# A change to a kernel

A Trainium2 kernel in raw Bass. Each change is traced through the code before it is run; then its result is given, and at the end why.

## The inputs

From the reference program:

~~~python
D_MODEL = 1024
BATCH = 1
SEQ = 256
DEPTH = 1
HEAD_DIM = 64
DIL_GROUPS = ((128, 1), (512, 4), (2048, 16))
N_DIL_GROUPS = 3
A_HEADS_PER_GROUP = 4
A_HEADS = N_DIL_GROUPS * A_HEADS_PER_GROUP
A_WIDTH = A_HEADS * HEAD_DIM
A_OUT = A_HEADS_PER_GROUP * HEAD_DIM
SB_HEADS = 8
SB_WIDTH = SB_HEADS * HEAD_DIM
BLOCK = 128
ROPE_THETA = 10000.0
MEM_LEN = 256
X_HEADS = 4
X_HEAD_DIM = 128
X_WIDTH = X_HEADS * X_HEAD_DIM
D_FF = ((8 * D_MODEL // 3 + 127) // 128) * 128
CONV_WIDTH = 3
EPS = 1e-6
IN_COLS = 3 * A_WIDTH + 3 * SB_WIDTH + 2 * D_MODEL
DEPTH_2 = 2
CHUNK = 64
D_POOL = D_MODEL // 4
POOL_WINDOWS = (2, 4, 8, 16)
N_POOL_GROUPS = len(POOL_WINDOWS)
POOL_GROUP = D_POOL // N_POOL_GROUPS
D_GMLP = 3 * D_MODEL // 8
GMLP_HEADS = 4
GMLP_HEAD_DIM = D_GMLP // GMLP_HEADS
GMLP_BLOCK = 128
D_CONV = D_MODEL - D_POOL - D_GMLP
CONV_WIDTH_2 = 31
D_MIX = D_POOL + D_GMLP + D_CONV
D_IN = D_POOL + 2 * D_GMLP + 2 * D_CONV
D_FF_2 = 2816
N_EXPERTS = 8
TOP_K = 2
def setup_inputs(seed=0):
    out = dict(first_inputs(seed))
    for name, value in second_inputs(seed + 1).items():
        if name != "x":
            out[name + "_2"] = value
    return out
def setup_inputs(seed=0):
    import zlib
    import numpy as np
    out = dict(_drawn_inputs(seed))
    spreads = {}
    factors = {'b_gate': 8.0,
     'ln_x_g': 4.219,
     'ln_mem_g': 7.967,
     'ln_ffn_g': 6.452,
     'conv_b': 8.0,
     'gm_norm_g_2': 3.542,
     'conv_ln_b_2': 3.648,
     'conv_pw_b_2': 2.989}
    for name, (base, spread) in spreads.items():
        noise = np.random.default_rng([zlib.crc32(name.encode()), seed]).standard_normal(out[name].shape)
        drawn = base * np.exp(spread * noise) if base else spread * noise
        out[name] = __import__('jax').numpy.asarray(drawn.astype(out[name].dtype))
    for name, factor in factors.items():
        out[name] = (out[name] * factor).astype(out[name].dtype)
    return out
~~~

## The kernel

This version passes the check below. Parts that the changes do not touch are left out, as marked.

~~~python
from contextlib import ExitStack
import numpy as np
import concourse.bass as bass
from concourse import mybir
F = mybir.dt.float32
FR = mybir.dt.float32r
I32 = mybir.dt.int32
ALU = mybir.AluOpType
ACT = mybir.ActivationFunctionType
AX = mybir.AxisListType.X
CAP = 128
NEG = -1.0e30
# ... lines 13 to 60 left out
        for to in range(256):
# ... lines 62 to 85 left out
    def op(self, fn, *waits, inc=True):
        self.wait(*waits)
        if inc:
            self.n += 1
            self.items.append(lambda e: fn(e).then_inc(self.sem, 1))
        else:
            self.items.append(fn)
        return (self.sem, self.n)
# ... lines 94 to 111 left out
class Banks:
    def __init__(self, banks):
        self.aps, self.free, self.order, self.at = banks, [[] for _ in banks], list(range(len(banks))), 0
    def use(self, order):
        self.order, self.at = list(order), 0
# ... lines 117 to 120 left out
def program(nc, x, mem, consts, w, out, cap):
    ctx = ExitStack()
    with ctx:
        def sem(name):
            return ctx.enter_context(nc.semaphore(name))
        def at(name, shape, off, dt=F):
            n = int(np.prod(shape[1:])) * 4
            assert off + n <= nc.sbuf_usable_end, (name, off, n)
            return nc.alloc_sbuf_tensor_at(name, shape, dt, offset=off)
        arena = nc.sbuf_bytes_remaining() if callable(nc.sbuf_bytes_remaining) else nc.sbuf_bytes_remaining
        base = nc.sbuf_usable_end - arena
        base += -base % 32
        KB = 1024
        splitH = [at(f"splitH{i}", [128, 2048], base + 16 * KB * i, FR) for i in range(3)]
        splitL = [at(f"splitL{i}", [128, 2048], base + 16 * KB * i + 8 * KB, FR) for i in range(3)]
        b0 = base + 48 * KB
        raw = [at(f"raw{i}", [128, 2048], b0 + 8 * KB * i) for i in range(5)]
        splitH.append(at("splitH3", [128, 2048], b0 + 24 * KB, FR))
        splitL.append(at("splitL3", [128, 2048], b0 + 32 * KB, FR))
        b0 += 40 * KB
# ... lines 141 to 146 stand in the diff
        cb = at("cb", [128, 256], b0)
        prm = at("prm", [128, 512], b0 + KB)
        sm = at("sm", [128, 256], b0 + 3 * KB)
        ph = b0 + 4 * KB
        ident, ones = cb[:, 0:128], cb[:, 128:256]
        banks = [ctx.enter_context(nc.psum_tensor(f"bank{i}", [128, 512], F)) for i in range(8)]
        ps = Banks(banks)
        pe, act, dve, pool, sp = (Queue(sem(n)) for n in ("s_pe", "s_act", "s_dve", "s_pool", "s_sp"))
        engines = [pe, act, dve, pool]
        def fence():
            toks = [q.now() for q in engines]
            for q in engines:
                q.wait(*[t for t in toks if t[1]])
            return [t for t in toks if t[1]]
        small = [Count(sem(f"s_small{i}")) for i in range(60)]
# ... lines 162 to 246 left out
        class Weights:
            def __init__(self, between):
# ... lines 249 to 254 left out
                self.ready = {}
# ... lines 256 to 296 left out
            def split_half(self, q):
# ... lines 298 to 300 left out
                a = act.op(lambda e: e.activation(h[:, o], r[:, o], ACT.Copy), landed)
                d = dve.op(lambda e: e.tensor_tensor(l[:, o], r[:, o], h[:, o].bitcast(F), ALU.subtract), a, landed)
                self.halves[q] = [a, d]
                if q == 1:
                    self.user[0] = 0
                    self.ready[0] = self.halves[0] + self.halves[1]
                    self.slots[s] = (r, self.slots[s][1], self.ready[0])
# ... lines 308 to 312 left out
            def begin_split(self):
# ... lines 314 to 324 left out
                a = act.op(lambda e: e.activation(h[:, 0:size], r[:, 0:size], ACT.Copy), self.landed[n], over)
                def residual():
# ... lines 327 to 329 left out
                    self.ready[n] = [a, d]
# ... lines 331 to 338 left out
            def take(self, key, depth=None):
# ... lines 340 to 349 left out
                return v[0], v[1], self.ready[n], n
# ... lines 351 to 362 left out
            return e.matmul(o, ll, rh, start=False, stop=stop)
        def chunks_of(product, kcs, by, ready, *waits):
            if by is None or not pe.news([by[b] for _, b in kcs]):
                def f(e):
                    for q, (a, b) in enumerate(kcs):
                        last = product(e, q, a, b)
                    return last
                return pe.op(f, ready, *waits)
            for q, (a, b) in enumerate(kcs):
                t = pe.op(lambda e, q=q, a=a, b=b: product(e, q, a, b), ready, by[b], *waits)
            return t
        def wstat(W_, o, nH, nL, m, kcs, start, stop, *waits, by=None):
            H, L, ready, _ = W_
            def product(e, q, a, b):
# ... lines 377 to 382 stand in the diff
                return mm3(e, o, nH[:, b, tb * 128:(tb + 1) * 128], nL[:, b, tb * 128:(tb + 1) * 128],
                           H[:, a, cols[0]:cols[1]], L[:, a, cols[0]:cols[1]],
                           start and q == 0, stop and q == len(kcs) - 1)
            return chunks_of(product, kcs, by, ready, *waits)
        def k8(t):
            return t[:, :].rearrange("p (c n) -> p c n", c=8)
        nAH, nAL, nBH, nBL = k8(RAH), k8(RAL), k8(RBH), k8(RBL)
        def split_from_psum(h, l, src, *waits, scale=None):
            a = act.op(lambda e: e.activation(h, src, ACT.Copy) if scale is None else
                       e.activation(h, src, ACT.Identity, scale=scale), *waits)
            if scale is None:
                d = dve.op(lambda e: e.tensor_tensor(l, src, h.bitcast(F), ALU.subtract), a, *waits)
            else:
                d = dve.op(lambda e: e.scalar_tensor_tensor(l, src, scale, h.bitcast(F), ALU.mult,
# ... lines 397 to 405 left out
        def newton(cols, t):
# ... lines 407 to 412 left out
            for _ in range(3):
# ... lines 414 to 440 left out
        def unit_rows(src, scr, r, tr):
            got = {}
            for q, c0, c1 in ((dve, 0, 256), (act, 640, 1024), (dve, 256, 640)):
                ts = []
                for tb in range(2):
# ... lines 446 to 448 left out
                    else:
                        ts.append(act.op(lambda e, tb=tb, c0=c0, c1=c1: e.activation(
                            scr[:, tb, c0:c1], src[:, tb, c0:c1], ACT.Copy, scale=r[:, tb:tb + 1]), tr[tb]))
# ... lines 452 to 454 left out
        def norm_cols(scr, ts, gname, g0, H, L, *waits, ks=range(8)):
            got = []
            for k in ks:
                b = ps.take()
                def f(e, b=b, k=k):
                    for tb in range(2):
                        last = e.transpose(banks[b][:, tb * 128:tb * 128 + 128],
                                           scr[:, tb, k * 128:(k + 1) * 128], ident)
                    return last
                t = pe.op(f, ts[k], ps.free[b])
                g = split_from_psum(H[:, k, :], L[:, k, :], banks[b][:, 0:256], t, *waits,
# ... lines 466 to 469 left out
        def norm_T(src, scr, gname, g0, H, L, slot, *waits):
            ts = norm_rows(src, scr, slot, *waits)
            got = norm_cols(scr, ts, gname, g0, H, L, *waits)
# ... lines 473 to 482 left out
        def param_loads(which, row, eng):
            loads = []
            for name, k in which:
# ... lines 486 to 498 left out
        def cload(t, first, last, eng=None):
# ... lines 500 to 528 left out
        def over_columns(R, D, td, *waits):
            b = ps.take()
            def f(e):
                for tb in range(2):
                    last = e.matmul(banks[b][:, 128 * tb:128 * tb + 128], ones, D[:, tb, :], start=True, stop=True)
                return last
            t = pe.op(f, td, lc, ps.free[b])
            tR = act.op(lambda e: e.activation(R[:, :], banks[b][:, 0:256], ACT.Copy), t, *waits)
# ... lines 537 to 540 left out
            def f(e):
                for tb in range(2):
                    last = e.transpose(banks[b][:, tb * 128:tb * 128 + 128], src[:, tb, k * 128:(k + 1) * 128], ident)
                return last
            return b, pe.op(f, ps.free[b], lc, *waits)
        def split_rows(bt, gname, H, L, k):
            b, t = bt
            g = split_from_psum(H[:, k, :], L[:, k, :], banks[b][:, 0:256], t, tprm, scale=pcol(gname, k))
# ... lines 549 to 561 left out
        tprm.append(act.op(lambda e, b=b: e.activation(prm[:, 0:16], banks[b][:, 0:16], ACT.Copy), t))
        ps.free[b] = list(tprm)
        turned += [turn_rows(X, k, lx) for k in range(2, 7)]
        nx = [split_rows(turned[k], "ln_mix_g", nAH, nAL, k) for k in range(4)]
        turned.append(turn_rows(X, 7, lx))
        W.split_half(0)
        nx += [split_rows(turned[k], "ln_mix_g", nAH, nAL, k) for k in range(4, 8)]
# ... lines 569 to 573 left out
        def other_params():
            b = ps.take()
            def f(e):
                for i in range(4):
                    last = e.transpose(banks[b][:, i * 128:(i + 1) * 128], stage[:, i, :], ident)
                return last
            t = pe.op(f, rest, ps.free[b])
            tp = act.op(lambda e: e.activation(prm[:, 16:512], banks[b][:, 16:512], ACT.Copy), t)
# ... lines 582 to 592 left out
        yTH = at("yTH", [128, 6, 256], ph + 60 * KB, FR)
        yTL = at("yTL", [128, 6, 256], ph + 66 * KB, FR)
        all8 = [(k, k) for k in range(8)]
        def evac(dst, src, *waits, eng=act):
            if eng is act:
                return act.op(lambda e: e.activation(dst, src, ACT.Copy), *waits)
# ... lines 599 to 615 left out
        Wt = W.take("qk", 1)
# ... lines 617 to 619 left out
        for ks in (all8[:4], all8[4:]):
            pair_t = [wstat(first, banks[pair[m]][:, 0:256], nAH, nAL, m, ks, ks[0][0] == 0, ks[0][0] == 4,
                            ps.free[pair[m]], by=parts) for m in range(2)]
# ... lines 623 to 635 left out
        for unit in range(2, 12):
# ... lines 637 to 639 left out
            t = wstat(Wt, banks[b][:, 0:256], nAH, nAL, unit % 2, all8, True, True, ps.free[b], by=nx)
# ... lines 641 to 668 left out
        def put(dstf, toks, r, tr):
            def g(tb, src, t):
                toks.append(act.op(lambda e: e.activation(dstf(tb), src, ACT.Copy, scale=r[:, tb:tb + 1]), t, tr[tb]))
# ... lines 672 to 674 left out
        for s, _ in enumerate(v_proj("va", 512, put(lambda tb: vA[:, tb, 0:512], va_t, rx, trx), nAH, nAL, nx)):
# ... lines 676 to 685 left out
        Wt = W.take("va2")
        for tb in range(2):
            b = ps.take()
            t = tstat(Wt, banks[b][:, 0:256], nAH, nAL, tb, all8, (0, 256), True, True, ps.free[b])
            va_t.append(act.op(lambda e, b=b, tb=tb: e.activation(
                vA[:, tb, 512:768], banks[b][:, 0:256], ACT.Copy, scale=rx[:, tb:tb + 1]), t, trx[tb]))
# ... lines 692 to 697 left out
        def fill_b():
            for s in range(4):
                Wt = W.take("qkb")
                for m in range(2):
                    u = 2 * s + m
                    b = ps.take()
                    t = wstat(Wt, banks[b][:, 0:256], nAH, nAL, m, all8, True, True, ps.free[b])
# ... lines 705 to 710 left out
            yield from v_proj("vb", 512, put(lambda tb: vB[:, tb, :], vb_t, rx, trx), nAH, nAL, nx)
# ... lines 712 to 726 left out
        def attn_a():
# ... lines 728 to 730 left out
            for i in range(len(its) + 2):
                if i < len(its):
                    j, tb = its[i]
                    W_ = 128 * (tb + 1)
# ... lines 735 to 739 left out
                    def f(e, W_=W_, heads=heads, place=place, tb=tb):
                        for g, h in heads:
                            b, c = place(g)
                            p0 = (h % 2) * 64
                            last = e.matmul(banks[b][:, c:c + W_], qA[p0:p0 + 64, h // 2, tb * 128:tb * 128 + 128],
                                            kA[p0:p0 + 64, h // 2, 0:W_], start=True, stop=True)
                        return last
                    need = [qk_ready[h // 2] for _, h in heads] + [qk_ready[6 + h // 2] for _, h in heads]
# ... lines 748 to 764 left out
                    n = 3 * W_
# ... lines 766 to 770 left out
                if 1 <= i <= len(its):
# ... lines 772 to 776 left out
                    def f(e, S=S, nblk=nblk, bk=bk):
                        for x_ in range(nblk):
                            last = e.transpose(banks[bk[x_ // 4]][:, (x_ % 4) * 128:(x_ % 4) * 128 + 128],
                                               S[:, x_ * 128:(x_ + 1) * 128], ident)
                        return last
                    t = pe.op(f, st[q], [ps.free[b] for b in bk])
                    free[q % 2] = [t]
                    ev = []
                    for y_, b in enumerate(bk):
                        n = min(4, nblk - 4 * y_) * 128
                        ev.append(evac(Pt[:, 512 * y_:512 * y_ + n], banks[b][:, 0:n], t, st.get(("v", q - 2))))
                        ps.free[b] = [ev[-1]]
                    st[("t", q)] = ev
# ... lines 790 to 794 left out
                    def f(e, Pt=Pt, j=j, tb=tb, b=b):
                        blocks = [(g, sb) for g in range(3) for sb in range(tb + 1)]
                        for x_, (g, sb) in enumerate(blocks):
                            h = 4 * g + j
                            last = e.matmul(banks[b][(j % 2) * 64:(j % 2) * 64 + 64, tb * 128:tb * 128 + 128],
                                            vA[:, sb, h * 64:(h + 1) * 64], Pt[:, x_ * 128:(x_ + 1) * 128],
                                            start=(x_ == 0), stop=(x_ == len(blocks) - 1))
                        return last
# ... lines 803 to 811 left out
        def weave(main, filler, n=1):
            at_ = 0
            for _ in main:
# ... lines 815 to 818 left out
            for _ in filler:
# ... lines 820 to 833 left out
                        def f(e, b=b, p0=p0, i=i):
                            e.matmul(banks[b][:, 0:256], kB[p0:p0 + 64, i, 0:128], qB[p0:p0 + 64, i, :],
                                     start=True, stop=True)
                            return e.matmul(banks[b][:, 256:384], kB[p0:p0 + 64, i, 128:256],
                                            qB[p0:p0 + 64, i, 128:256], start=True, stop=True)
# ... lines 839 to 855 left out
                        def f(e, b=b, l=l, n=n):
                            e.matmul(banks[b][:, 0:384], suf, l[:, n:n + 384], start=True, stop=False)
                            return e.matmul(banks[b][:, 128:256], ones, l[:, n + 256:n + 384], start=False,
                                            stop=True)
# ... lines 860 to 871 left out
                    def f(e, aT=aT, b=b, q=q):
                        for p0, n, h in ((0, 0, 2 * q), (64, 384, 2 * q + 1)):
                            e.matmul(banks[b][p0:p0 + 64, 0:256], vB[:, 0, h * 64:(h + 1) * 64],
                                     aT[:, n:n + 256], start=True, stop=False)
                            last = e.matmul(banks[b][p0:p0 + 64, 128:256], vB[:, 1, h * 64:(h + 1) * 64],
                                            aT[:, n + 256:n + 384], start=False, stop=True)
                        return last
# ... lines 879 to 891 left out
        def fill_gates():
            for s in range(4):
                for q, key in enumerate(("ga", "gb")):
                    Wt = W.take(key, 2)
                    for m in range(2):
                        u = 2 * s + m
                        b = ps.take()
                        t = wstat(Wt, banks[b][:, 0:256], nAH, nAL, m, all8, True, True, ps.free[b])
# ... lines 900 to 917 left out
        Wt = W.take("bra")
# ... lines 919 to 925 left out
        for s in range(4):
# ... lines 927 to 948 left out
            ta = act.op(lambda e, h=h, v=v: e.activation(h, v, ACT.Copy), tm_, mixf)
# ... lines 950 to 954 left out
        def down(Wt, nH, nL, kcs, start, stop, *waits, by=None, acc=(0, 1, 2, 3)):
            got = []
            for i, b in enumerate(acc):
                half = i % 2
                got.append(tstat(Wt, banks[b][:, :], nH, nL, i // 2, kcs, (512 * half, 512 * half + 512),
                                 start, stop, ps.free[b] if start else None, *waits, by=by))
# ... lines 961 to 993 left out
        class Lazy:
            def __init__(self, gcol, H, L, rows, home, table):
                self.gcol, self.H, self.L, self.rows, self.table = gcol, H, L, rows, table
# ... lines 997 to 1003 left out
                def f(e):
                    for tb in range(2):
                        last = e.transpose(banks[b][:, tb * 128:tb * 128 + 128],
                                           X[:, tb, k * 128:(k + 1) * 128], ident)
                    return last
                self.tp = pe.op(f, self.tx[0][k // 4], self.tx[1][k // 4], ps.free[b])
                return self.tp
            def split(self, k, b, t):
                self.n[k] = split_from_psum(self.H[:, k, :], self.L[:, k, :], banks[b][:, 0:256], t,
                                            scale=self.gcol(k))
                ps.free[b] = self.n[k]
            def last_slab(self, Wt, nH, nL, kcs, *waits, by=None, acc=(0, 1, 2, 3), spare=(4, 5, 6, 7)):
                self.tx = ([None, None], [None, None])
                self.acc, self.spare = acc, spare
                def bank(i):
                    h = i % 2
                    return tstat(Wt, banks[acc[i]][:, :], nH, nL, i // 2, kcs, (512 * h, 512 * h + 512),
                                 False, True, *waits, by=by)
# ... lines 1022 to 1053 left out
            def first_pair(self, Wt, bk):
                nH, nL = self.H, self.L
                for m in range(2):
                    wstat(Wt, banks[bk[m]][:, 0:256], nH, nL, m, all8[:4], True, False, ps.free[bk[m]], by=self.n)
                self.later()
                tt = [wstat(Wt, banks[bk[m]][:, 0:256], nH, nL, m, all8[4:], False, True, by=self.n)
                      for m in range(2)]
                W.release(Wt[3], tt[1])
                return tt
            def spread(self):
                R, D, td = self.R, self.D, self.td
                b = ps.take()
                def f(e):
                    for tb in range(2):
                        last = e.matmul(banks[b][:, 128 * tb:128 * tb + 128], ones, D[:, tb, :],
                                        start=True, stop=True)
                    return last
                t = pe.op(f, td, ps.free[b])
                self.tR = act.op(lambda e: e.activation(R[:, :], banks[b][:, 0:256], ACT.Copy), t)
                ps.free[b] = [self.tR]
            def second_pair(self, Wt, bk, between=None):
                tt = [wstat(Wt, banks[bk[0]][:, 0:256], self.H, self.L, 0, all8, True, True, ps.free[bk[0]], by=self.n)]
# ... lines 1076 to 1078 left out
                tt.append(wstat(Wt, banks[bk[1]][:, 0:256], self.H, self.L, 1, all8, True, True, ps.free[bk[1]],
                                by=self.n))
                W.release(Wt[3], tt[1])
                return tt
            def scaled(self, dst, src, *waits):
                return dve.op(lambda e: e.tensor_tensor(dst, src, self.R[:, :], ALU.mult), self.tR, *waits)
# ... lines 1085 to 1087 left out
        lz = Lazy(gain("ln_x_g", 0), nAH, nAL, Rows(0), ph + 50 * KB, ACT.Exp)
        for s in range(4):
            Wt = W.take("wo", 2 if s == 3 else 3)
            kcs = [(0, 2 * s), (1, 2 * s + 1)]
            if s < 3:
                t = down(Wt, mixH, mixL, kcs, s == 0, False, by=n1, acc=acc_wo)
                W.release(Wt[3], t[3])
            else:
                lz.last_slab(Wt, mixH, mixL, kcs, by=n1, acc=acc_wo, spare=(0, 1, 2, 3))
        ps.use([4, 5, 6, 7, 0, 1, 2, 3])
        q_t = {}
        tt = []
        bk = [ps.take() for _ in range(4)]
        tt += lz.first_pair(W.take("xq", 1), bk[0:2])
        tt += lz.second_pair(W.take("xq", 1), bk[2:4])
        for u in range(4):
            q_t[u] = lz.scaled(qB[:, u, :], banks[bk[u]][:, 0:256], tt[u])
# ... lines 1105 to 1113 left out
                def f(e, b=b, i=i):
                    for tb in range(2):
                        last = e.matmul(banks[b][:, 256 * tb:256 * tb + 256], qB[:, i, tb * 128:tb * 128 + 128],
                                        kX[:, i, :], start=True, stop=True)
                    return last
# ... lines 1119 to 1138 left out
                def f(e, b=b, q=q):
                    for mb in range(2):
                        for tb in range(2):
                            last = e.transpose(banks[b][:, 256 * mb + 128 * tb:256 * mb + 128 * tb + 128],
                                               SC[q % 2][:, 256 * tb + 128 * mb:256 * tb + 128 * mb + 128], ident)
                    return last
# ... lines 1145 to 1151 left out
                def f(e, b=b, q=q):
                    for mb in range(2):
                        last = e.matmul(banks[b][:, 0:256], vX[:, mb, q * 128:(q + 1) * 128],
                                        PT[q % 2][:, 256 * mb:256 * mb + 256], start=(mb == 0), stop=(mb == 1))
                    return last
# ... lines 1157 to 1162 left out
        for s in range(2):
            Wt = W.take("xo", 3 - s)
            kcs = [(0, 2 * s), (1, 2 * s + 1)]
            if s < 1:
                t = down(Wt, yTH, yTL, kcs, True, False, by=o_t)
                W.release(Wt[3], t[3])
            else:
                uH = at("uH", [128, 8, 256], ph + 12 * KB, FR)
                uL = at("uL", [128, 8, 256], ph + 46 * KB, FR)
                lz = Lazy(gain("ln_ffn_g", 0), uH, uL, Rows(0), ph + 43 * KB, ACT.Silu)
                lz.last_slab(Wt, yTH, yTL, kcs, by=o_t)
# ... lines 1174 to 1190 left out
        py = at("py", [128, 2, 256], ph + 59 * KB)
# ... lines 1192 to 1194 left out
        rtH = at("rtH", [128, 8, 8], ph + 72 * KB + 256, FR)
        rtL = at("rtL", [128, 8, 8], ph + 72 * KB + 512, FR)
# ... lines 1197 to 1216 left out
        def ffn(lz, conv, nxt, loads):
            hfree = {i: None for i in range(4)}
            gfree = {0: None, 1: None}
            hT = {}
            t = None
            nn = []
            ps.use([0, 2, 1, 3, 4])
            def opening(early, G, V, Y, ev):
# ... lines 1225 to 1228 left out
                def scale(q):
                    bk, tt = early[q]
                    for m in range(2):
                        rows[q, m] = lz.scaled(up[q][m][:, :], banks[bk[m]][:, 0:256], tt[m])
# ... lines 1233 to 1256 left out
                ev[1] = dve.op(lambda e: e.tensor_tensor(Y[:, :, :], G[:, :, :], V[:, :, :], ALU.mult),
                               end[1, 0], end[1, 1], tg)
                return rest
            for i in range(12):
# ... lines 1261 to 1264 left out
                if i < 11:
                    G, V, Y = fb[i % 2], fb[2 + i % 2], fb[4 + i % 2]
                    ev = {}
                    early = []
                    if i == 0:
                        bk = [ps.take() for _ in range(4)]
                        early.append((bk[0:2], lz.first_pair(W.take("ug", 1), bk[0:2])))
                        Wt = W.take("uv", 1)
                        if conv:
                            ps.use([4, 5, 6, 7])
                            ts = unit_rows(X, scr, lz.r, lz.tr)
                            def left():
                                nn.extend(norm_cols(scr, ts, "ln_ffn_g", 0, nAH, nAL, ks=range(4))[0])
                            early.append((bk[2:4], lz.second_pair(Wt, bk[2:4], left)))
                            nn.extend(norm_cols(scr, ts, "ln_ffn_g", 0, nAH, nAL, ks=range(4, 8))[0])
                            rest_of_split = opening(early, G, V, Y, ev)
                        else:
                            early.append((bk[2:4], lz.second_pair(Wt, bk[2:4])))
                            nn.extend(lz.n)
                    for which, key in enumerate(("ug", "uv")):
                        if i == 0:
                            bk, tt = early[which]
                        else:
# ... lines 1288 to 1301 stand in the diff
                                else:
                                    tq = dve.op(lambda e, G=G, Y=Y, m=m, src=src: e.tensor_tensor(Y[:, m, :], G[:, m, :], src, ALU.mult),
                                                tq, ev[0], gfree[i % 2])
                                ev[which].append(tq)
                            if i > 0 and (which == 0 or i < 10):
                                W.ahead(2)
                            continue
                        if i == 0:
                            continue
                        D = (G, V)[which]
                        last = []
                        for m in range(2):
                            ch = 22 * which + 2 * i + m
                            src, tq = banks[bk[m]][:, 0:256], tt[m]
                            wc = [prm[:, CW + 44 * k + ch:CW + 44 * k + ch + 1] for k in range(3)]
                            ta = act.op(lambda e, D=D, m=m, src=src, wc=wc, ch=ch: e.activation(
                                D[:, m, :], src, ACT.Identity, bias=pcol("conv_b", ch), scale=wc[2]),
                                tq, gfree[i % 2])
# ... lines 1320 to 1324 left out
                        if which == 0:
                            ev[0] = act.op(lambda e, G=G: e.activation(G[:, :, :], G[:, :, :], ACT.Silu), last)
                        else:
                            ev[1] = dve.op(lambda e, G=G, V=V, Y=Y: e.tensor_tensor(
                                Y[:, :, :], G[:, :, :], V[:, :, :], ALU.mult), last, ev[0], gfree[i % 2])
                        if which == 0 or i < 10:
# ... lines 1331 to 1334 left out
                    ta = act.op(lambda e, h=h, yf=yf: e.activation(h, yf, ACT.Copy), ev[1], hfree[i % 4])
                    tl = dve.op(lambda e, h=h, l=l, yf=yf: e.tensor_tensor(l, yf, h.bitcast(F), ALU.subtract), ta)
                    gfree[i % 2] = [ta, tl]
                    if conv and i == 0:
# ... lines 1339 to 1354 left out
        class BothRows(Rows):
# ... lines 1356 to 1380 left out
            def residual(self):
                t = newton([[stat(q, 0, tb) for q in (0, 5, 6)] for tb in range(2)], self.t1)
                return lambda: [act.op(lambda e, tb=tb: e.activation(X[:, tb, :], xg[:, tb, :], ACT.Copy,
# ... lines 1384 to 1390 left out
        nxt = Lazy(lambda k: gg[:, k:k + 1], nAH, nAL, both, ph + 70 * KB, ACT.Sigmoid)
        tx = ffn(lz, True, nxt, first_loads)
        lz, ll, lcn = nxt, got["layer"], got["band"]
        def mixers(l, lz, ll, tx, nxt):
# ... lines 1395 to 1420 left out
            def some_taps(n):
                for _ in range(n):
                    next(dve_taps, None)
            def glu(u, bk, tt):
                t = lz.scaled(sgc[:, u, :], banks[bk[1]][:, 0:256], tt[1])
                ps.free[bk[1]] = [t]
                t = act.op(lambda e: e.activation(sgc[:, u, :], sgc[:, u, :], ACT.Sigmoid), t)
                t = lz.scaled(sgc[:, u, :], sgc[:, u, :], t)
                th[u] = dve.op(lambda e: e.tensor_tensor(hc[:, u, 32:288], banks[bk[0]][:, 0:256], sgc[:, u, :],
                                                         ALU.mult), tt[0], t, hz)
                ps.free[bk[0]] = [th[u]]
            bk = [ps.take() for _ in range(4)]
            tt = lz.first_pair(W.take("mc", 1), bk[0:2])
            tt += lz.second_pair(W.take("mc", 1), bk[2:4])
            ps.use([4, 5, 6, 7, 0, 2, 1, 3])
            glu(1, bk[0:2], tt[0:2])
            W.ahead(1)
            some_taps(3)
            glu(2, bk[2:4], tt[2:4])
# ... lines 1440 to 1442 left out
            tt = [wstat(Wt, banks[bk[m]][:, 0:256], nAH, nAL, m, all8, True, True, ps.free[bk[m]], by=ndy)
                  for m in range(2)]
            W.release(Wt[3], tt[1])
            some_taps(6)
            glu(0, bk, tt)
            if l == 0:
                scale_residual = lz.rows.residual()
            def put_r(dstf, toks, *waits):
                def g(tb, src, t):
                    toks.append(act.op(lambda e: e.activation(dstf(tb), src, ACT.Copy, scale=lz.r[:, tb:tb + 1]),
# ... lines 1453 to 1456 left out
            for _ in v_proj("mv", 384, put_r(lambda tb: vn[:, tb, :], tv), nAH, nAL, ndy):
# ... lines 1458 to 1463 left out
            for _ in v_proj("mu", 384, put_r(lambda tb: uu[:, tb, :], tu), nAH, nAL, ndy):
                some_taps(5)
            b = ps.take()
            def f(e, b=b):
                for h in range(4):
                    last = e.transpose(banks[b][:, h * 128:(h + 1) * 128], wsr[:, h, :], ident)
                return last
# ... lines 1471 to 1480 left out
            for tb in range(2):
                b = ps.take()
                t = tstat(Wt, banks[b][:, 0:256], nAH, nAL, tb, all8, (0, 256), True, True, ps.free[b])
# ... lines 1484 to 1494 left out
                def f(e, b=b, m=m):
                    for q in range(2):
                        o, g = banks[b][64 * q:64 * q + 64, :], 2 * m + q
                        e.matmul(o[:, 0:256], at_rows[:, 0, 64 * g:64 * g + 64], band[:, g, 0:256],
                                 start=True, stop=False)
                        last = e.matmul(o[:, 128:256], at_rows[:, 1, 64 * g:64 * g + 64], band[:, g, 256:384],
                                        start=False, stop=True)
                    return last
# ... lines 1503 to 1508 left out
                def f(e, b=b, tb=tb):
                    for h in range(4):
                        last = e.matmul(banks[b][:, 96 * h:96 * h + 96], wsT[:, h, :],
                                        vn[:, tb, 96 * h:96 * h + 96], start=True, stop=True)
                    return last
# ... lines 1514 to 1522 left out
            def f(e, b=b):
                for k in range(31):
                    last = e.matmul(banks[b][:, 0:256], diag[:, k, :], hc[:, 0, 2 + k:258 + k],
                                    start=(k == 0), stop=(k == 30))
                return last
# ... lines 1528 to 1535 left out
                def f(e, b=b, m=m):
                    for q in range(2):
                        last = e.matmul(banks[b][64 * q:64 * q + 64, 0:256], plw[64 * q:64 * q + 64, m, :],
                                        py[64 * q:64 * q + 64, m, :], start=True, stop=True)
                    return last
# ... lines 1541 to 1546 left out
                def f(e, b=b, u=u):
                    for tb in range(2):
                        last = e.transpose(banks[b][:, 128 * tb:128 * tb + 128],
                                           yg[:, tb, 128 * u:128 * u + 128], ident)
                    return last
# ... lines 1552 to 1558 left out
                def f(e):
                    for u in range(3):
                        last = e.matmul(banks[b][:, 0:256], ones, src[:, u, :], start=(u == 0), stop=(u == 2))
                    return last
                return b, pe.op(f, ps.free[b], *waits)
            Wt = W.take("mo", 0)
            down(Wt, catH, catL, [(0, 0), (1, 1)], True, False, by=cat)
# ... lines 1566 to 1568 left out
            def down_half(tb, kcs):
                for i in (2 * tb, 2 * tb + 1):
                    tstat(Wt, banks[i][:, :], catH, catL, tb, kcs, (512 * (i % 2), 512 * (i % 2) + 512), False, False,
                          by=cat)
# ... lines 1573 to 1583 left out
            def f(e, b=b):
                for tb in range(2):
                    for u in range(3):
                        last = e.matmul(banks[b][:, 2 * tb:2 * tb + 2], sq[:, u, 128 * tb:128 * tb + 128],
                                        ones[:, 0:2], start=(u == 0), stop=(u == 2))
                return last
            t = pe.op(f, td, ps.free[b])
            down(Wt, catH, catL, [(1, 3)], False, False, by=cat)
# ... lines 1592 to 1601 left out
            def f(e, b=b):
                for tb in range(2):
                    last = e.matmul(banks[b][:, 128 * tb:128 * tb + 128], ones, rs[:, tb, 0:128],
                                    start=True, stop=True)
                return last
# ... lines 1607 to 1609 left out
            down(Wt, catH, catL, [(0, 4)], False, False, by=cat)
# ... lines 1611 to 1622 left out
                def f(e, b=b, u=u):
                    for k in range(3):
                        last = e.matmul(banks[b][:, 0:256], pww[:, k, 128 * u:128 * u + 128], sq[:, k, :],
                                        start=(k == 0), stop=(k == 2))
                    return last
# ... lines 1628 to 1638 left out
            down(Wt, catH, catL, [(1, 5)], False, False, by=cat)
            W.release(Wt[3], pe.now())
            Wt = W.take("mo", 2)
            nxt.last_slab(Wt, catH, catL, [(0, 6), (1, 7)], by=cat)
# ... lines 1643 to 1648 left out
        nxt = Lazy(gain("norm2_g_2", 0), nAH, nAL, Rows(0), ph + 43 * KB, ACT.Silu)
        mixers(0, lz, ll, tx, nxt)
        lz, tx = nxt, nxt.tx
# ... lines 1652 to 1656 left out
        nxt = Lazy(gain("norm1_g_2", 8), nAH, nAL, Rows(0), ph + 70 * KB, ACT.Sigmoid)
        tx = ffn(lz, False, nxt, second_loads)
        lz, ll, lg, lr, lc2 = nxt, got["layer"], got["grow"], got["rt"], got["c2"]
        t_rtH = act.op(lambda e: e.activation(rtH[:, :, :], rt[:, :, :], ACT.Copy), lr)
# ... lines 1661 to 1664 left out
        lz = nxt
# ... lines 1666 to 1669 left out
        Pm = at("Pm", [128, 2, 256], ph + 18 * KB, FR)
        Pt = [at(f"Pt{i}", [128, 512], ph + (13, 20)[i] * KB, FR) for i in range(2)]
        hTH = [at(f"hTH{i}", [128, 512], ph + 22 * KB + 4 * KB * i, FR) for i in range(2)]
        hTL = [at(f"hTL{i}", [128, 512], ph + 24 * KB + 4 * KB * i, FR) for i in range(2)]
        yH = at("yH", [128, 1024], ph + 30 * KB, FR)
        yL = at("yL", [128, 1024], ph + 34 * KB, FR)
        sg = [at(f"sg{i}", [128, 512], ph + 38 * KB + 4 * KB * i) for i in range(2)]
        hh = [at(f"hh{i}", [128, 512], ph + 40 * KB + 4 * KB * i) for i in range(2)]
        iota, before, tie, eidx = c2[:, 0:128], c2[:, 128:256], c2[:, 256:320], c2[:, 320:328]
# ... lines 1679 to 1685 left out
            def f(e, b=b, half=half):
                for k in range(4 * half, 4 * half + 4):
                    last = mm3(e, banks[b][0:8, 0:256], rtH[:, k, :], rtL[:, k, :], nBH[:, k, :], nBL[:, k, :],
                               k == 0, k == 7)
                return last
# ... lines 1691 to 1693 left out
        t = act.op(lambda e, b=b: e.activation(lgT[0:8, :], banks[b][0:8, 0:256], ACT.Copy), t)
        ps.free[b] = [t]
# ... lines 1696 to 1699 left out
        def f(e, b=b):
            for tb in range(2):
                last = e.transpose(banks[b][:, 8 * tb:8 * tb + 8], lgT[0:8, 128 * tb:128 * tb + 128],
                                   ident[0:8, 0:8])
            return last
        t = pe.op(f, t, ps.free[b])
        lgf = row_load(grow[:, :], w["final_g_2"], 1024, txg)
        tokH = RAH[:, :].rearrange("p (b d) -> p b d", b=2)
        tokL = RAL[:, :].rearrange("p (b d) -> p b d", b=2)
        L = rr[:, 0:16].rearrange("p (t e) -> p t e", t=2)
# ... lines 1710 to 1718 left out
        ps.free[b] = [t]
        lj = L.unsqueeze(2).broadcast_to([128, 2, 8, 8])
        le = L.unsqueeze(3).broadcast_to([128, 2, 8, 8])
# ... lines 1722 to 1730 left out
        lz.r, lz.tr = lz.rows.finish(tn)
        trh = [[act.op(lambda e, o=o, tb=tb: e.activation(tokH[:, tb, o], scr[:, tb, o], ACT.Copy,
# ... lines 1733 to 1735 left out
        def f(e):
            e.matmul(banks[b][:, 0:8], before, sel[:, 0, :], start=True, stop=True)
            e.matmul(banks[b][:, 8:16], before, sel[:, 1, :], start=True, stop=False)
            return e.matmul(banks[b][:, 8:16], ones, sel[:, 0, :], start=False, stop=True)
        tp = pe.op(f, tsel, lc2, ps.free[b])
        bn = 0
        def f(e):
            e.matmul(banks[bn][:, 0:8], ones, sel[:, 0, :], start=True, stop=False)
            return e.matmul(banks[bn][:, 0:8], ones, sel[:, 1, :], start=False, stop=True)
        tn = pe.op(f, tsel, ps.free[bn])
        ps.free[bn] = [tn]
        t = dve.op(lambda e: e.scalar_tensor_tensor(rr[:, 48:64], banks[b][:, 0:16], 1000.0, rr[:, 32:48],
                                                    ALU.add, ALU.mult), tp)
        ps.free[b] = [t]
# ... lines 1750 to 1756 left out
        def behind_first_gather():
            W.grow([at("rawx_scr", [128, 2048], ph)], [trh, lrow])
            t = [dve.op(lambda e, tb=tb: e.tensor_scalar(L[:, tb, :], L[:, tb, :], lz.r[:, tb:tb + 1], None,
                                                         ALU.mult), tl, lz.tr[tb]) for tb in range(2)]
            tm1 = dve.op(lambda e: e.tensor_reduce(m1, L, AX, ALU.max, negate=True), t)
            t = [act.op(lambda e, tb=tb: e.activation(gate[:, tb, :], L[:, tb, :], ACT.Exp,
# ... lines 1763 to 1773 left out
        xgH = [RBH[:, 0:1024], RBH[:, 1024:2048], at("xgH2", [128, 1024], ph + 62 * KB, FR)[:, :]]
        xgL = [RBL[:, 0:1024], RBL[:, 1024:2048], at("xgL2", [128, 1024], ph + 66 * KB, FR)[:, :]]
        xgH, xgL = ([v.rearrange("p (c s) -> p c s", c=8) for v in q] for q in (xgH, xgL))
        misc = Banks(banks)
        misc.free = ps.free
        def experts(jobs, posof, gateof, ready0, gates0, between=None):
# ... lines 1780 to 1782 left out
            gfree = {}
# ... lines 1784 to 1787 left out
            def turn_picks(p):
                b = misc.take()
                def f(e):
                    for j in pairs[p]:
                        for tb in range(2):
                            o = 256 * (j % 2) + 128 * tb
                            last = e.transpose(banks[b][:, o:o + 128],
                                               Pm[:, tb, 128 * (j % 2):128 * (j % 2) + 128].bitcast(F), ident)
                    return last
# ... lines 1797 to 1799 left out
                ps.free[b] = [act.op(lambda e: e.activation(Pt[p % 2][:, 0:n], banks[b][:, 0:n], ACT.Copy), t, busy)]
                for j in pairs[p]:
                    st["pt", j] = ps.free[b]
            def collect(p, n, low, *waits):
                b = misc.take()
                src, dst = (tokL, xgL) if low else (tokH, xgH)
                w_ = 128 * len(pairs[p])
                def f(e):
                    for c in range(2):
                        for tb in range(2):
                            d = 128 * (2 * n + c)
                            last = e.matmul(banks[b][:, 256 * c:256 * c + w_], src[:, tb, d:d + 128], Pm[:, tb, 0:w_],
                                            start=(tb == 0), stop=(tb == 1))
                    return last
                t = pe.op(f, st["p", p], ps.free[b], *waits)
                st["gathered", p] = t
                def evict():
                    got = []
                    for j in pairs[p]:
# ... lines 1819 to 1821 left out
                        if low:
                            g = dve.op(lambda e, o=o, sv=sv: e.tensor_copy(o, sv), *wt)
                        else:
                            g = act.op(lambda e, o=o, sv=sv: e.activation(o, sv, ACT.Copy), *wt)
# ... lines 1826 to 1841 left out
                def f(e, b=b, half=half):
                    e.matmul(banks[b][:, :], placed(j, tb), yH[:, 512 * half:512 * half + 512], start=True, stop=False)
                    return e.matmul(banks[b][:, :], placed(j, tb), yL[:, 512 * half:512 * half + 512], start=False,
                                    stop=True)
# ... lines 1846 to 1854 left out
                        def f(e, bb=bb, o=o, y=y, start=start):
                            for tb in range(2):
                                last = e.matmul(banks[bb[tb]][:, :], placed(j, tb), y[:, o], start=start, stop=not start)
                            return last
# ... lines 1859 to 1863 left out
            def turn(q):
                b = misc.take()
                def f(e, b=b, q=q):
                    for k in range(4):
                        last = e.transpose(banks[b][:, 128 * k:128 * k + 128],
                                           hh[q % 2][:, 128 * k:128 * k + 128], ident)
                    return last
                t = pe.op(f, st[("h", q)], ps.free[b])
                gfree[("h", q % 2)] = [t]
                st[("ht", q)] = split_from_psum(hTH[q % 2][:, :], hTL[q % 2][:, :], banks[b][:, :], t,
                                                gfree.get(("t", q % 2)))
# ... lines 1875 to 1882 left out
            for n in range(4):
                high = collect(0, n, False, hrow[n // 2])
                low = collect(0, n, True, lrow_[n // 2])
# ... lines 1886 to 1891 left out
            for c in range(len(chunks) + 1):
                held = []
                if c < len(chunks):
                    j, i = chunks[c]
                    bk = {}
                    for which, key in enumerate(("moe_wg_2", "moe_wu_2")):
                        b = ps.take()
                        for s in range(2):
                            H, Lw, rdy, n = W.take(key)
                            def f(e, b=b, s=s, H=H, Lw=Lw, j=j):
                                for k in range(4):
                                    kk = 4 * s + k
                                    last = mm3(e, banks[b][:, :], xgH[j % 3][:, kk, :], xgL[j % 3][:, kk, :],
                                               H[:, k, :], Lw[:, k, :], s == 0 and k == 0, s == 1 and k == 3)
                                return last
# ... lines 1907 to 1936 left out
                if c > 0:
# ... lines 1938 to 1940 left out
                    for s in range(2):
                        H, Lw, rdy, n = W.take("moe_wd_2")
# ... lines 1943 to 1946 left out
                        def f(e, some, s=s, H=H, Lw=Lw, q=q, i=i):
                            for k, half in some:
                                kk = 2 * s + k
                                last = mm3(e, banks[half][:, :], hTH[q % 2][:, 128 * kk:128 * kk + 128],
                                           hTL[q % 2][:, 128 * kk:128 * kk + 128],
                                           H[:, k, 512 * half:512 * half + 512],
                                           Lw[:, k, 512 * half:512 * half + 512],
                                           i == 0 and s == 0 and k == 0, i == 6 and s == 1 and k == 1)
                            return last
# ... lines 1956 to 2066 left out
            def f(e):
                with e.If(overflow[q] > 0):
                    for item in inner:
                        item(e)
                with e.Else():
                    if n1 > n0:
                        e.wait_ge(q.sem, n0)
                        e.sem_inc(q.sem, n1 - n0)
                    for count, inc in dmas.items():
                        if count.n > inc:
                            e.wait_ge(count.sem, count.n - inc)
                        e.sem_inc(count.sem, inc)
# ... lines 2079 to 2089 left out
        def _(e):
# ... lines 2091 to 2093 left out
        def _(e):
# ... lines 2095 to 2097 left out
        def _(e):
# ... lines 2099 to 2101 left out
        def _(e):
# ... lines 2103 to 2105 left out
        def _(e):
# ... lines 2107 to 2127 left out
~~~

## The check

Each version is built for the chip and then run in the instruction-level simulator with its race detector on. The run must end, and the outputs must be finite and agree with the reference within bounds. A version can fail by a data race, a semaphore race, a deadlock, NaN or inf, wrong values, a read of memory that it has not written, or a refusal by the build. The simulator fills memory that was never written with NaN and refuses most reads of bytes that still belong to an earlier tile.

## Change 1, to the kernel above

~~~diff
--- before.py
+++ after.py
@@ -141,6 +141,7 @@
         X = at("X", [128, 2, 1024], b0)
         RAH = at("RAH", [128, 2048], b0 + 8 * KB, FR)
         RAL = at("RAL", [128, 2048], b0 + 16 * KB, FR)
+        RA = at("RA", [128, 2, 2048], b0 + 8 * KB, FR)
         RBH = at("RBH", [128, 2048], b0 + 24 * KB, FR)
         RBL = at("RBL", [128, 2048], b0 + 32 * KB, FR)
         b0 += 40 * KB
@@ -377,6 +378,19 @@
                 return mm3(e, o, H[:, a, m * 128:(m + 1) * 128], L[:, a, m * 128:(m + 1) * 128],
                            nH[:, b, :], nL[:, b, :], start and q == 0, stop and q == len(kcs) - 1)
             return chunks_of(product, kcs, by, ready, *waits)
+        def wstat_wide(W_, b, m, *waits):
+            H, L, ready, _ = W_
+            o = banks[b][:, :].rearrange("p (q t) -> p q t", q=2)
+            def f(e):
+                for k in range(8):
+                    h, l = H[:, k, m * 128:(m + 1) * 128], L[:, k, m * 128:(m + 1) * 128]
+                    if k:
+                        e.matmul(o[:, 0, :], l, nAH[:, k, :], start=False, stop=False)
+                    last = e.matmul(o, h, RA[:, :, 256 * k:256 * k + 256], start=k == 0, stop=k == 7)
+                    if k == 0:
+                        last = e.matmul(o[:, 0, :], l, nAH[:, k, :], start=False, stop=False)
+                return last
+            return pe.op(f, ready, *waits)
         def tstat(W_, o, nH, nL, tb, kcs, cols, start, stop, *waits, by=None):
             H, L, ready, _ = W_
             def product(e, q, a, b):
@@ -1288,14 +1302,23 @@
                             Wt = W.take(key, 2 if i < 10 else 1)
                             bk = [ps.take(), ps.take()]
                             tt = [wstat(Wt, banks[bk[m]][:, 0:256], nAH, nAL, m, all8, True, True,
-                                        ps.free[bk[m]], by=nn) for m in range(2)]
+                                        ps.free[bk[m]], by=nn) if conv else
+                                  wstat_wide(Wt, bk[m], m, ps.free[bk[m]], nn) for m in range(2)]
                             W.release(Wt[3], tt[1])
                         if not conv:
                             ev[which] = []
                             for m in range(2):
                                 src = up[which][m][:, :]
-                                tq = lz.scaled(src, banks[bk[m]][:, 0:256], tt[m], ev[0] if which else gfree[i % 2])
-                                ps.free[bk[m]] = [tq]
+                                if i == 0:
+                                    tq = lz.scaled(src, banks[bk[m]][:, 0:256], tt[m], ev[0] if which else None)
+                                    ps.free[bk[m]] = [tq]
+                                else:
+                                    low = act.op(lambda e, src=src, b=bk[m]: e.activation(
+                                        src, banks[b][:, 256:512], ACT.Copy), tt[m], gfree[(i + 1) % 2])
+                                    tq = dve.op(lambda e, src=src, b=bk[m]: e.tensor_tensor(
+                                        src, src, banks[b][:, 0:256], ALU.add), low, gfree[i % 2])
+                                    ps.free[bk[m]] = [low, tq]
+                                    tq = lz.scaled(src, src, tq)
                                 if which == 0:
                                     tq = act.op(lambda e, G=G, m=m, src=src: e.activation(G[:, m, :], src, ACT.Silu),
                                                 tq, gfree[i % 2])
~~~

### Trace

1. The diff, hunk by hunk.
- Hunk 1: new tensor `RA` [128, 2, 2048] float32r at `b0 + 8 * KB`, 16 KiB, over the bytes of `RAH` and `RAL`.
- Hunk 2: new `wstat_wide`, writing the whole of `banks[b]` as [128, 2, 256] and reading the weight halves `H`, `L`, then `nAH` and `RA`. One `s_pe` increment, on the last matmul.
- Hunk 3a: for `i > 0` and `conv` false, `wstat_wide` replaces `wstat`, with `nn` passed as a plain wait.
- Hunk 3b: the non-conv evacuation splits. At `i == 0` the `gfree[i % 2]` wait becomes `None`. At `i > 0` ScalarE copies columns 256:512 into `up[which][m]`, VectorE adds columns 0:256, then `lz.scaled` runs in place. It touches `s_act`, `s_dve`, `ps.free`, `gfree`.

2. `RA` layout. A row is 2 × 2048 × 4 = 16384 bytes from `b0 + 8 KB`. `RA[:, 0, :]` is `RAH`, `RA[:, 1, :]` is `RAL` at `b0 + 16 KB`, and the end meets `RBH` at `b0 + 24 KB`. No space is added. With `k8`, `nAH[:, k, :]` is `RAH[:, 256k:256k+256]`. At k = 0 the slice `RA[:, :, 0:256]` is chunk 0 of high and of low; at k = 7 `RA[:, :, 1792:2048]` ends exactly at 2048. The middle step is 2048 elements inside a row of 4096, so the pattern stays in its partition's row and well below the 16-bit step limit.

3. Who writes those bytes under the name `RA`? Nothing: `split_from_psum` writes them as `self.H[:, k, :]` and `self.L[:, k, :]`, that is under `RAH` and `RAL`, for `nxt = Lazy(gain("norm2_g_2", 0), nAH, nAL, ...)`. The check refuses most reads of bytes that still belong to an earlier tile. `RA` is allocated after `RAH` and `RAL` over the same bytes, never written, and read first by the wide matmul at i = 1, k = 0. The bytes hold valid data, but their last writer is another tensor. Every other overlay printed is written under its own name before use: `splitH3` over `raw[3]` is a destination of the split, and the token view of these same bytes is built as `tokH = RAH[:, :].rearrange(...)`, a view of the written tensor. `RA` is a second allocation, and its first access is a read of bytes owned by `RAH` and `RAL`. This read happens on every schedule.

4. Operand legality. Moving operand [128, 2, 256] is 512 columns, the output is 512 fp32, exactly one 2 KiB bank. Stationary `h` and `l` are [128, 128] float32r, moving `RA` and `nAH` are float32r, the same types `mm3` receives. The VectorE add takes one SBUF and one PSUM input and writes SBUF. The ScalarE copy reads PSUM fp32. No printed operand breaks a hardware rule.

5. Accumulation flags. k = 0: the wide matmul has `start=True`, which by the Trainium skill's page "PSUM — Partial Sum Buffer" clears the bits of the bank and sets them on the 512 columns written. Then `o[:, 0, :]` with `start=False` adds l·nH on columns 0:256. k = 1 to 7: the narrow product comes first, then the wide one, both adding. k = 7 ends on the wide matmul with `stop=True`, which carries the increment. Columns 0:256 hold Σ(h·nH + l·nH), columns 256:512 hold Σ h·nL. Their sum is three products; the body of `mm3` is left out except for its last line, and its name and operands agree with that set. Only the order of addition changes.

6. Waits of the product. `pe.op(f, ready, *waits)` waits on the weight split, `ps.free[bk[m]]` and `nn`, which is `lz.n` in this branch. All eight chunks are thus written before the read. With `ps.use([0, 2, 1, 3, 4])`, trip 0 takes 0, 2, 1, 3; trip 1 would take 4, 0, 2, 1 if `take` rotates, though its lines are left out. Each bank's `ps.free` is `[low, tq]`, covering both readers, so the next whole-bank write is ordered behind them.

7. Bank conflict between ScalarE and VectorE on one bank? `low` reads columns 256:512 after `tt[m]`; the add reads columns 0:256 after `low`, and `low` completes after `tt[m]`. The two readers are serial, and the add is ordered behind the matmul through `low`. Banks `bk[0]` and `bk[1]` differ, so `low` of m = 1 beside the add of m = 0 is harmless.

8. Reuse of `up[which][m]`: does `low` at trip i overwrite it under a reader from trip i−1? `low` waits on `gfree[(i + 1) % 2]`. At i = 1 that is `gfree[0]`, set at the end of trip 0; at i = 2 `gfree[1]`, set at trip 1; at i = 10 `gfree[1]`, set at trip 9. `gfree[i % 2] = [ta, tl]` and `ta` waits on `ev[1]`, the list of `Y = G * src` products. Those read `up[1][m]` and wait on `ev[0]`, the Silu reads of `up[0][m]`. Every reader of the previous trip is complete, which is stronger than the removed `gfree[i % 2]`.

9. The removed `ev[0] if which` wait at `i > 0`. It matters only if `up[1][m]` shares bytes with `up[0][m]`; the definition of `up` is left out. In `opening`, `up[q][m]` is written for each q and m as separate rows. The product `Y` still waits on `ev[0]`. At i = 0, `gfree[0]` was `None`, so that branch is unchanged.

10. Same-engine neighbours. The add waits on `low`; `lz.scaled(src, src, tq)` waits on the add and `self.tR`; Silu and the `Y` product wait on the scaled result. Each read-after-write has its semaphore. For a cycle: ScalarE runs low0, Silu0, low1, Silu1; Silu0 needs VectorE's add0 and scaled0, which need only low0 and tokens of earlier trips. Every token waited on was issued earlier in program order, so no cycle forms, and `op` counts the increments itself.

11. Weighing. Flags, shapes, bank order and buffer reuse close on printed lines, and the values would be right. The remaining fault is step 3: the first wide matmul of the second `ffn` call reads `RA[:, :, 0:256]`, bytes written only under `RAH` and `RAL`. The doubt is whether the ownership rule covers a fixed-offset alias made with `alloc_sbuf_tensor_at`; the Trainium skill does not say, and if it is tracked by address alone the version would pass. The rule as the check states it points to a refused read, and the forecast is a failure there, at i = 1, k = 0.

Verdict before the run: it reads memory that it has not written, or goes out of bounds (chance of passing: 40 in 100).

### Result

The version read memory that it had not written, or went out of bounds.

~~~text
RuntimeError: Attempt to read data for sbuf tensor RA_65 (id: 22) accessed memory that's potentially conflicting with
  - RAH_63 (line 129, 
~~~

## Trying a fix

Step 3 found this. The message names the read tensor `RA_65` and the conflicting `RAH_63`, both from the allocation in `at` (line 129), and is cut after that. A repair needs one allocation, with `RAH` and `RAL` as its views, so every existing write counts as `RA`'s.

~~~diff
--- before.py
+++ after.py
@@ -140,7 +140,6 @@
         b0 += 40 * KB
         X = at("X", [128, 2, 1024], b0)
-        RAH = at("RAH", [128, 2048], b0 + 8 * KB, FR)
-        RAL = at("RAL", [128, 2048], b0 + 16 * KB, FR)
         RA = at("RA", [128, 2, 2048], b0 + 8 * KB, FR)
+        RAH, RAL = RA[:, 0, :], RA[:, 1, :]
         RBH = at("RBH", [128, 2048], b0 + 24 * KB, FR)
         RBL = at("RBL", [128, 2048], b0 + 32 * KB, FR)
~~~

The splits through `nAH` and `nAL` now write the same tensor that the wide matmul reads, and the addresses stay as they were. `k8` and the `tokH` and `tokL` views slice with `[:, :]`, which an access pattern accepts as the bank slices do. The risk is a left-out line that needs `RAH` or `RAL` as a tensor handle, or a race in the new evacuation that the refused read hid. Both seem less likely than a pass. Chance of passing: 85 in 100.

The patched version passed the check.

The pass confirms that the views build and that reads through `RA` now meet writes to the same tensor; it says nothing of a chip, where the patched version was not run. By the code the addresses, waits and instructions are unchanged, so only the check's view of ownership changes; nothing of the change is given up.

## Why change 1 failed

The deciding rule comes from the check: most reads under one tensor of bytes that still belong to another are refused. Before the change, the splits for the second `ffn` call and its `wstat` reads both went through `nAH` and `nAL`, which are views of `RAH` and `RAL`. By the code only the checker objects: the wide matmul waits on `nn`, the tokens of those writes, and both versions address the same bytes. A chip run of either version: not run.

The trace in hindsight. Step 3 decided it, and holds. One sentence of step 6 is too wide: a bank evacuated at i = 0 has `ps.free` set to `[tq]`, not `[low, tq]`, which covers its one printed reader. Step 6 also leaves out that `spread` takes a bank from `ps`; its caller is not printed, so the banks of trip 1 may be others than 4, 0, 2, 1. The claim of step 11 that flags, shapes, bank order and buffer reuse "close on printed lines" is false, since steps 5, 6, 8 and 9 rest partly on left-out lines. The result settles the doubt of step 11: the ownership rule does cover an alias made with `alloc_sbuf_tensor_at`, so that doubt was given too much weight. Among the steps resting on left-out lines: step 3 (that the other overlays are written under their own names first), step 5 (the body of `mm3`), step 6 (the rotation in `take`), step 8 (the line setting `h` and `yf`, and the rest of the loop tail), step 9 (the definition of `up`). The patched version keeps `wstat_wide` and the evacuation unchanged and passes, so the simulator accepts them together.

To carry over. When a change allocates a new tensor at a fixed offset over bytes that other tensors already hold, to get a wider view, check that those bytes are written under the new name before its first read; a write through any view sliced from one allocation counts for the others on its bytes, but a second allocation that is only read has no such write.
